# A change to a kernel

A Trainium2 kernel in Tile. Each change is traced through the code before it is run; then its result is given, and at the end why.

## The inputs

From the reference program:

~~~python
D_MODEL = 1024
BATCH = 1
SEQ = 1024
DEPTH = 2
DEC_BATCH = 8
DEC_SEQ = 1
PAST_LEN = 8192
PAGE_SIZE = 128
N_MIXERS = 2
N_CONV_LAYERS = (DEPTH + 1) // 2
N_RWKV_LAYERS = DEPTH // 2
N_META = 16
CONV_WIDTH = 31
CONV_BUF = CONV_WIDTH - 1
HEAD_SIZE = 64
N_HEADS = D_MODEL // HEAD_SIZE
D_FF = 4 * D_MODEL
DECAY_LORA = 64
AAA_LORA = 64
GATE_LORA = 128
RMS_EPS = 1e-6
LN_EPS = 1e-5
GN_EPS = 64e-5
L2_EPS = 1e-12
kernel_name = "hybrid_conformer_conv_rwkv7_step"
_drawn_inputs = setup_inputs
def setup_inputs(seed: int = 0) -> dict:
    key = jax.random.key(seed)
    ks = iter(jax.random.split(key, 64))
    D = D_MODEL
    NC = N_CONV_LAYERS
    NR = N_RWKV_LAYERS
    def nrm(shape, scale):
        return jax.random.normal(next(ks), shape, jnp.float32) * scale
    def uni(shape, lo, hi):
        return jax.random.uniform(next(ks), shape, jnp.float32, lo, hi)
    return {
        "x_prompt": nrm((BATCH, SEQ, D), 1.0),
        "x_sample": nrm((DEC_BATCH, DEC_SEQ, D), 1.0),
        "state_conv": nrm((NC, DEC_BATCH, CONV_BUF, D), 0.5),
        "state_shift": nrm((NR, DEC_BATCH, D), 1.0),
        "state_wkv": nrm((NR, DEC_BATCH, N_HEADS, HEAD_SIZE, HEAD_SIZE), 0.3),
        "meta_tokens": nrm((N_META, D), 1.0),
        "norm_mix": 1.0 + nrm((DEPTH, D), 0.05),
        "norm_mlp": 1.0 + nrm((DEPTH, D), 0.05),
        "norm_final": 1.0 + nrm((D,), 0.05),
        "conv_w_pw1": nrm((NC, D, 2 * D), D ** -0.5),
        "conv_b_pw1": nrm((NC, 2 * D), 0.02),
        "conv_w_dw": nrm((NC, CONV_WIDTH, D), CONV_WIDTH ** -0.5),
        "conv_b_dw": nrm((NC, D), 0.02),
        "conv_ln_g": 1.0 + nrm((NC, D), 0.05),
        "conv_ln_b": nrm((NC, D), 0.02),
        "conv_w_pw2": nrm((NC, D, D), D ** -0.5),
        "conv_b_pw2": nrm((NC, D), 0.02),
        "rwkv_x_mix": uni((NR, 6, D), 0.0, 1.0),
        "rwkv_w_r": nrm((NR, D, D), D ** -0.5),
        "rwkv_w_k": nrm((NR, D, D), D ** -0.5),
        "rwkv_w_v": nrm((NR, D, D), D ** -0.5),
        "rwkv_w_o": nrm((NR, D, D), D ** -0.5),
        "rwkv_w0": uni((NR, D), -3.0, 1.0),
        "rwkv_w1": nrm((NR, D, DECAY_LORA), 0.5 * D ** -0.5),
        "rwkv_w2": nrm((NR, DECAY_LORA, D), 0.5 * DECAY_LORA ** -0.5),
        "rwkv_a0": nrm((NR, D), 0.1),
        "rwkv_a1": nrm((NR, D, AAA_LORA), 0.5 * D ** -0.5),
        "rwkv_a2": nrm((NR, AAA_LORA, D), 0.5 * AAA_LORA ** -0.5),
        "rwkv_g1": nrm((NR, D, GATE_LORA), D ** -0.5),
        "rwkv_g2": nrm((NR, GATE_LORA, D), GATE_LORA ** -0.5),
        "rwkv_k_k": 0.85 + nrm((NR, D), 0.05),
        "rwkv_k_a": 1.0 + nrm((NR, D), 0.05),
        "rwkv_r_k": nrm((NR, N_HEADS, HEAD_SIZE), 0.1),
        "rwkv_gn_g": 1.0 + nrm((NR, D), 0.05),
        "rwkv_gn_b": nrm((NR, D), 0.02),
        "w_mlp_in": nrm((DEPTH, D, D_FF), D ** -0.5),
        "w_mlp_out": nrm((DEPTH, D_FF, D), D_FF ** -0.5),
    }
def setup_inputs(seed=0):
    import zlib
    import numpy as np
    out = dict(_drawn_inputs(seed))
    spreads = {}
    factors = {'conv_b_pw1': 2.681, 'conv_ln_b': 3.063, 'rwkv_gn_g': 3.55, 'rwkv_gn_b': 8.0}
    for name, (base, spread) in spreads.items():
        noise = np.random.default_rng([zlib.crc32(name.encode()), seed]).standard_normal(out[name].shape)
        drawn = base * np.exp(spread * noise) if base else spread * noise
        out[name] = __import__('jax').numpy.asarray(drawn.astype(out[name].dtype))
    for name, factor in factors.items():
        out[name] = (out[name] * factor).astype(out[name].dtype)
    return out
~~~

## The kernel

This version passes the check below. Parts that the changes do not touch are left out, as marked.

~~~python
from contextlib import ExitStack
from itertools import chain
import concourse.bass as bass
import concourse.tile as tile
from concourse import mybir
from concourse.masks import make_identity
F32 = mybir.dt.float32
F32R = mybir.dt.float32r
BF16 = mybir.dt.bfloat16
AF = mybir.ActivationFunctionType
ALU = mybir.AluOpType
AX = mybir.AxisListType
PSUM = bass.MemoryType.PSUM
P = 128
D = 1024
KT = D // P
# ... lines 17 to 22 left out
CW = 31
CB = CW - 1
HS = 64
# ... lines 26 to 29 left out
N1 = 272
CHUNKS = [(1, 4), (5, 4), (9, 4), (13, 4)]
N2 = 344
# ... lines 33 to 39 left out
def hybrid_step(tc, x_prompt, x_sample, state_conv, state_shift, state_wkv, meta_tokens,
# ... lines 41 to 50 left out
    with ctx:
        def pool(stack, name, bufs, **kw):
            return stack.enter_context(tc.tile_pool(name=name, bufs=bufs, reuse_waits="tile", **kw))
        consts = pool(ctx, "consts", 1)
        ident = consts.tile([P, P], F32, name="ident")
        make_identity(nc, ident)
        ones_d = consts.tile([P, P], F32, name="ones_d")
        nc.vector.memset(ones_d, 1.0 / D)
        eps_t = consts.tile([P, 4], F32, name="eps_t")
# ... lines 60 to 74 left out
        d_dec = dram.tile([6, DEC, D], F32, name="d_dec")
        d_yd = dram.tile([DEC, D], F32, name="d_yd")
        vecs = [
# ... lines 78 to 84 left out
            ("w0", rwkv_w0.rearrange("l (k p) -> (l k) p", p=P)),
            ("a0", rwkv_a0.rearrange("l (k p) -> (l k) p", p=P)),
            ("x_mix", rwkv_x_mix.rearrange("l j (k p) -> (l j k) p", p=P)),
            ("k_k", rwkv_k_k.rearrange("l (k p) -> (l k) p", p=P)),
# ... lines 89 to 94 stand in the diff
        for name, ap in vecs:
            n = ap.shape[0]
            if nrow // P != (nrow + n - 1) // P:
# ... lines 98 to 103 left out
        def vec(name, i):
            c = col[name] + i
            return pvec[:, c:c + 1]
        cur = {}
        def open_tmp(stack, nmax, tag, bufs=3, **kw):
            cur["n"] = nmax
            cur["tmp"] = pool(stack, f"tmp{tag}", bufs, **kw)
            cur["stat"] = pool(stack, f"stat{tag}", 1, **kw)
        def stat(name, tag, bufs, w=None):
            return cur["stat"].tile([P, w or cur["n"]], F32, name=name, tag=tag, bufs=bufs)
        def open_weights(stack, raw_bufs, bufs, tag):
            if raw_bufs:
                cur["raw"] = pool(stack, f"wraw{tag}", raw_bufs)
            cur["wsp"] = pool(stack, f"wsp{tag}", 1)
            cur["bufs"] = bufs
        def split(hi, lo, src, eng_lo):
            nc.scalar.copy(hi, src)
            eng_lo.tensor_sub(lo, src, hi.bitcast(F32))
        def load_raw(src, shape, name):
            a, b = shape
            raw = cur["raw"].tile([P, 8 * P], F32, name=f"{name}_raw", tag="raw")
            nc.sync.dma_start(raw[:, :a * b].rearrange("p (a b) -> p a b", a=a), src)
            return raw
        def load_w(src, shape, name, eng_lo, tag="w", raw=None):
            a, b = shape
            if raw is None:
                raw = load_raw(src, shape, name)
# ... lines 131 to 154 left out
        def bank(name, tag="mm"):
            return cur[tag].tile([P, 512], F32, name=name, tag=tag)
        def dense(w, act, n, name, fill=None):
            ps = bank(f"ps_{name}")
            for k in range(KT):
                mm3(ps[:, :n], (w[0][:, k, :], w[1][:, k, :]), (act[0][:, k, :n], act[1][:, k, :n]), k == 0, k == KT - 1)
                if fill and k == KT // 2 - 1:
                    fill()
            return ps
        def new_act(pl, name, nmax, tag="act"):
            return (pl.tile([P, KT, nmax], F32R, name=f"{name}_h", tag=f"{tag}h"),
# ... lines 166 to 175 stand in the diff
                        d = tt(f"sq_{name}{k}", "t1") if j else acc
                        nc.scalar.activation(d[:, :n], src[:, k, :n], AF.Square)
                        d = d[:, :n]
                    else:
                        d = src[:, k, :n]
# ... lines 181 to 191 stand in the diff
            nc.scalar.activation(sd[:, :n], ps[:, :n], AF.Sqrt, bias=eps_t[:, eps_i:eps_i + 1])
            rs = stat(f"rs_{name}", tag, bufs)
            nc.vector.reciprocal(rs[:, :n], sd[:, :n])
            return rs
        def mlp_in(pl, hv, n, layer, name):
            ah, al = new_act(pl, name, cur["n"])
            for k in range(KT):
                g = vec("norm_mlp", layer * KT + k)
# ... lines 200 to 207 stand in the diff
            calls = [0]
            def fill():
                calls[0] += 1
                for i, (it, n) in enumerate(its):
                    while seen[i] < n * calls[0] / points:
# ... lines 213 to 218 stand in the diff
            hid = {}
            def inp(j):
                w = load_col(w_in, j, f"wi{layer}_{groups[0][0]}_{j}", eng_w, "wi")
                for gn, hv, n, ah, al, rs in groups:
                    if j % 2 == 0:
# ... lines 224 to 234 stand in the diff
                for gn, hv, n, ah, al, rs in groups:
                    hh, hl = hid.pop((gn, b))
                    for m in range(KT):
# ... lines 238 to 244 stand in the diff
                inp(j)
                b, last = divmod(j - lag, 2)
                if b >= 0 and last:
                    out(b)
                if fill:
                    fill()
# ... lines 251 to 258 stand in the diff
            residp = [pool(l0, "resid00", 1)]
            cur["raw"] = pool(l0, "wraw0", 3)
            open_tmp(l0, N0, "0")
            residp.append(pool(l0, "resid01", 1))
            open_weights(l0, 0, {"wi": 3, "wo": 3}, 0)
            u = [upool.tile([P, KT, CB + N0], F32, name=f"u{g}") for g in range(3)]
            udec = upool.tile([P, KT, DEC], F32, name="udec")
            nc.gpsimd.memset(u[0][:, :, :CB], 0.0)
            h = {}
            def prompt_of(g):
                return min(G0[g][0] + G0[g][1], NP_TOK) - G0[g][0]
# ... lines 270 to 285 left out
            def load_x(pl, g):
                tiles = []
                for i, (c, w, parts) in enumerate(segments(g)):
# ... lines 289 to 291 left out
                    junk = pl.tile([P, D], BF16, name=f"xj{g}_{i}", tag="xj", bufs=1)
                    ss = stat(f"ss{g}_{i}", "ss", 4, 4)
# ... lines 294 to 298 left out
            def load_vecs(tiles):
                for i in tiles:
                    st = cur["raw"].tile([P, D], F32, name=f"stg{i}", tag="raw")[:, :P]
# ... lines 302 to 305 left out
                    pt = bank("ptp")
                    nc.tensor.transpose(pt[:, :P], st, ident)
                    nc.vector.tensor_copy(pvec[:, i * P:(i + 1) * P], pt[:, :P])
            def load_dw():
                wst = cur["raw"].tile([P, D], F32, name="wst", tag="raw")[:CW, :]
                nc.scalar.dma_start(wst, conv_w_dw.rearrange("l w c -> (l w) c"))
                pt = bank("ptw")
# ... lines 313 to 358 left out
            def conv(g):
                n, ug = prompt_of(g), u[g]
                for pair in range(0, KT, 2):
                    ms = (pair, pair + 1)
                    acc = {m: psc.tile([P, 512], F32, name=f"cv{g}_{m}", tag="cv") for m in ms}
                    for j in range(CW):
                        for m in ms:
                            if j == 0:
                                nc.vector.tensor_scalar(acc[m][:, :n], ug[:, m, 0:n], wdw[:, m, 0:1], vec("b_dw", m),
                                                        op0=ALU.mult, op1=ALU.add)
                            else:
                                nc.vector.scalar_tensor_tensor(acc[m][:, :n], ug[:, m, j:j + n], wdw[:, m, j:j + 1],
                                                               acc[m][:, :n], op0=ALU.mult, op1=ALU.add)
                        if j % 2:
                            yield 1
                    for m in ms:
                        nc.scalar.copy(ug[:, m, CB:CB + n], acc[m][:, :n])
            def conv_dec(c, c_col):
                sd = [decp.tile([P, D], F32, name=f"sdec{i}", tag="st", bufs=2)[:4 * CB, :] for i in range(2)]
                for i in range(2):
                    nc.sync.dma_start(sd[i], state_conv[0, 4 * i:4 * i + 4].rearrange("b w d -> (b w) d"))
                yield 1
                for m in range(KT):
                    win = decp.tile([P, DEC, CW], F32, name=f"win{m}", tag="win")
                    ps = bank(f"pw{m}", "x")
                    for i in range(2):
                        nc.tensor.transpose(ps[:, i * 4 * CB:(i + 1) * 4 * CB], sd[i][:, m * P:(m + 1) * P],
                                            ident[:4 * CB, :4 * CB])
                    nc.scalar.copy(win[:, :, :CB], ps[:, :DEC * CB].rearrange("p (b w) -> p b w", b=DEC))
                    nc.gpsimd.tensor_copy(win[:, :, CB:CW], udec[:, m, :].unsqueeze(2))
                    nc.vector.tensor_mul(win, win, wdw[:, m:m + 1, :].broadcast_to([P, DEC, CW]))
                    rd = decp.tile([P, DEC], F32, name=f"rd{m}", tag="rd")
                    nc.vector.tensor_reduce(rd, win, axis=AX.X, op=ALU.add)
                    nc.scalar.activation(c[:, m, c_col:c_col + DEC], rd, AF.Identity, bias=vec("b_dw", m))
                    yield 1
                for q in range(DEC):
                    i, b = divmod(q, 4)
                    nc.sync.dma_start(o_conv_sample[0, q, 0:CB - 1, :], sd[i][b * CB + 1:(b + 1) * CB, :])
                yield 1
            def conv_states():
                st = decp.tile([P, D], F32, name="cst", tag="st", bufs=2)
                sdn = decp.tile([P, D], F32, name="csd", tag="st", bufs=2)
                last = prompt_of(2)
                for half in range(2):
                    ps = bank(f"pcs{half}", "x")
                    pd = bank(f"pcd{half}", "x")
                    for q in range(4):
                        m = half * 4 + q
                        nc.tensor.transpose(ps[:CB, q * P:(q + 1) * P], u[2][:, m, last:last + CB], ident)
                        nc.tensor.transpose(pd[:DEC, q * P:(q + 1) * P], udec[:, m, :], ident)
                    nc.scalar.copy(st[:CB, half * 512:(half + 1) * 512], ps[:CB, :])
                    nc.scalar.copy(sdn[:DEC, half * 512:(half + 1) * 512], pd[:DEC, :])
                    yield 1
                nc.sync.dma_start(o_conv_prompt[0, 0], st[:CB, :])
                nc.sync.dma_start(o_conv_sample[0, :, CB - 1, :], sdn[:DEC, :])
# ... lines 414 to 419 stand in the diff
                parts = mean_parts(c, n, f"mu{g}", False)
                yield MW
                mu = mean_bcast(parts, n, f"mu{g}")
                yield 1
                for k in range(KT):
                    nc.vector.tensor_sub(c[:, k, :n], c[:, k, :n], mu[:, :n])
                yield 1
                parts = mean_parts(c, n, f"va{g}", True)
                yield MW
                rs = rstd_of(mean_bcast(parts, n, f"va{g}"), n, 1, f"ln{g}")
                yield 1
                ah, al = ln_act[g] = new_act(actp[0], f"ln{g}", N0)
                for k in range(KT):
                    t = tt(f"ln{g}_{k}", "t2")
                    nc.vector.tensor_mul(t[:, :n], c[:, k, :n], rs[:, :n])
                    s = tt(f"sl{g}_{k}", "t1")
                    nc.scalar.activation(s[:, :n], t[:, :n], AF.Silu, scale=vec("ln_g", k), bias=vec("ln_b", k))
                    split(ah[:, k, :n], al[:, k, :n], s[:, :n], nc.gpsimd)
                    yield 1
# ... lines 439 to 445 left out
            def norm_out(g):
                c0, n = G0[g]
                hv = h[g][:, :, :n]
                nc.sync.dma_start(d_h[:, :, c0:c0 + n], hv)
                parts = mean_parts(hv, n, f"d{g}", True)
                yield MW
                rs = rstd_of(mean_bcast(parts, n, f"d{g}"), n, 0, f"d{g}")
                yield 1
                for k in range(KT):
                    nc.vector.scalar_tensor_tensor(hv[:, k, :], hv[:, k, :], vec("norm_mix", KT + k), rs[:, :n],
                                                   op0=ALU.mult, op1=ALU.mult)
                    yield 1
                nc.sync.dma_start(d_hn[:, :, c0:c0 + n], hv)
            def post(g):
# ... lines 460 to 462 left out
                    nc.sync.dma_start(h[g][:, :, :n], d_x2)
                pw2(g, ln_act[g])
                hv = h[g][:, :, :n]
# ... lines 466 to 479 stand in the diff
                    pass
# ... lines 481 to 487 stand in the diff
                    tl = load_x(xin, g)
                    act = new_act(actp[(g + 1) % 2], f"hn{g}", N0)
                    transpose_x(g, tl, *act)
                    if g == 0:
                        load_dw()
                    pw1(g, act, fill if g else lambda: None)
                    if g == 0:
                        load_vecs(range(1, ntile))
                zt = xin.tile([P, D], F32, name="zt", tag="xt")[:, :KT * HS].rearrange("p (k t) -> p k t", k=KT)
# ... lines 497 to 500 left out
            hidp = pool(l0, "hidp0", 2)
            decp = pool(l0, "decw", 1)
            for _ in rest:
# ... lines 504 to 509 left out
        masks = pool(lm, "masks", 1)
# ... lines 511 to 545 left out
        hmean = masks.tile([P, P], F32, name="hmean")
# ... lines 547 to 551 left out
        cur["mm"] = pool(lm, "psum1", 4, space=PSUM)
        cur["x"] = pool(lm, "psx1", 1, space=PSUM)
        cur["w"] = pool(lm, "psw", 3, space=PSUM)
# ... lines 555 to 557 left out
        open_tmp(ld, N1, "1", 3, side="right")
        PB = [32 * (p // 2) + 2 * (p % 2) for p in range(KT)]
        hsel = masks.tile([P, PB[-1] + P], F32, name="hsel")
        nc.vector.memset(hsel, 0.0)
# ... lines 562 to 568 stand in the diff
            for q in range(2):
                nc.vector.memset(hs[HALF[q], :P].rearrange("p (i r) -> p i r", r=32)[:, :, 2 * o + q:2 * o + q + 1], 1.0)
            pt = bank(f"pth{o}", "x")
            nc.tensor.transpose(pt[:, :P], hs[:, :P], ident)
# ... lines 573 to 579 stand in the diff
        hvec = lambda b, p: half[:, (b == "a0") * KT + p:(b == "a0") * KT + p + 1]
        wc = masks.tile([P, KT, NCH], F32, name="wc")
        ddec = masks.tile([P, KT, 6, DEC], F32, name="ddec")
        omka = masks.tile([P, KT], F32, name="omka")
        nc.vector.tensor_scalar(omka, pvec[:, col["k_a"]:col["k_a"] + KT], -1.0, 1.0, op0=ALU.mult, op1=ALU.add)
        hnp = pool(ld, "hnp", 1)
        open_weights(ld, 3, {"w": 4}, "d")
        mixp = pool(ld, "mixp", 10)
        lorap = pool(ld, "lorap", 1)
        pr = pool(ld, "pr", 1)
        def open_ep(stack, bufs, tag):
            for name in ("ey", "ebv", "egt", "eq"):
                cur[name] = pool(stack, name + tag, bufs if name != "eq" else 1)
# ... lines 593 to 599 left out
        def prepare(g):
            c0, n = G1[g]
            npr = min(c0 + n, NP_TOK) - c0
            nm = lambda s, *a: f"{s}{g}" + "".join(f"_{x}" for x in a)
# ... lines 604 to 615 left out
                sst = cur["raw"].tile([P, D], F32, name="sst", tag="raw")
# ... lines 617 to 622 left out
                so = cur["raw"].tile([P, D], F32, name="so", tag="raw")
# ... lines 624 to 643 left out
        def mixer_in(g, tick, ahead):
# ... lines 645 to 647 left out
            ch0, ncg = CHUNKS[g]
            nm = lambda s, *a: f"{s}{g}" + "".join(f"_{x}" for x in a)
# ... lines 650 to 677 left out
            lo_ = lambda s: lorap.tile([P, N1], F32R, name=nm(s), tag=s)
            lwa, lg = (lo_("lwah"), lo_("lwal")), (lo_("lgh"), lo_("lgl"))
            def decay_rate():
                lf = lorap.tile([P, N1], F32, name=nm("lf"), tag="lf")
# ... lines 682 to 695 left out
            def t_(name, p, tag=None, bufs=1):
                return pr.tile([P, N1], F32, name=nm(name, p), tag=tag or name, bufs=bufs)
# ... lines 698 to 702 left out
            def second(parts, name):
                raw = cur["raw"].tile([P, D], F32, name=nm(name) + "_raw", tag="raw")
# ... lines 705 to 735 left out
            pn = bank(nm("pn"), "x")
# ... lines 737 to 740 left out
            for p in range(KT):
                both()
                ps = proj(next(wrkv), act, P, f"k{p}", both)
                k_ = t_("st", p + KT, "em", 2)
                nc.scalar.copy(k_[:, :n], ps[:, :n])
                nc.sync.dma_start(d_rk[:, p, 1, c0:c0 + n], k_[:, :n])
                sq = t_("sq", p, "rk", 2)
                nc.scalar.activation(sq[:, :n], ps[:, :n], AF.Square, scale=vec("k_k", p))
                add_pn()
                add_pn = to_pn(p, sq)
                ps = lora2(wg2, p, allp, lg, f"g{p}")
# ... lines 752 to 763 stand in the diff
            both = beside(ahead, (1, 2), VSLOW)
            n16 = lorap.tile([P, 5, KT, 16], F32, name=nm("n16"), tag="n16")
            if g == 0:
                nc.gpsimd.memset(n16[:, 4], 0.0)
            def finish(p, rk, ab, vv):
                def trace():
# ... lines 770 to 777 left out
                    pn_ = bank(nm("nn", p))
                    for c in range(ncg):
                        for q in range(2):
                            for j in range(2):
# ... lines 782 to 788 stand in the diff
                    if g == 0:
                        pm = bank(nm("nm", p))
                        for q in range(2):
                            o = slice(64 * q, 64 * q + META)
                            nc.tensor.matmul(pm[o, :META], ab[HALF[q], 4, 2, :META], ab[HALF[q], 4, 0, :META],
                                             start=True, stop=True, tile_position=(64 * q, 64 * q))
                            nc.vector.tensor_mul(n16[o, 4, p, :], pm[o, :META], nmask[o, 0, :])
                    pb = bank(nm("pk", p))
                    nc.tensor.matmul(pb[:, :n], hsum, rk[:, :n], start=True, stop=True)
                    bv = t_("bv", p, "bv", 2)
                    nc.vector.tensor_mul(bv[:, :n], vv[:, :n], pb[:, :n])
                    return lambda: nc.sync.dma_start(d_bv[:, p, c0:c0 + n], bv[:, :n])
                return trace
            def fetch(p):
                rk2 = pr.tile([P, 2, N1], F32, name=nm("rk2", p), tag="rk2", bufs=2)
# ... lines 804 to 806 left out
            for p, rk2 in ahead_of(fetch):
                both()
                if p == 0:
                    ps = proj(next(wrkv), act, P, f"v{p}", both)
                    wa2 = second([(HALF[0], rwkv_w2[0]), (HALF[1], rwkv_a2[0])], "wa2")
                    norms()
                wa = pr.tile([P, 2, N1], F32, name=nm("wa", p), tag="wa", bufs=2)
                for i, (b, nb) in enumerate((("w", "w0"), ("a", "a0"))):
                    pl = lora2(wa2, p, HALF[i], lwa, f"{b}{p}")
                    nc.scalar.activation(wa[:, i, :n], pl[:, :n], AF.Tanh, scale=0.5, bias=hvec(nb, p))
                nc.scalar.activation(wa[:, :, :n], wa[:, :, :n], AF.Copy, scale=0.5, bias=0.5)
                if p:
                    ps = proj(next(wrkv), act, P, f"v{p}", both)
                vv = t_("vv", p, "vv", 2)
                nc.scalar.copy(vv[:, :n], ps[:, :n])
                later()
# ... lines 823 to 829 stand in the diff
                nc.vector.tensor_tensor_scan(cum[:, :n], smask[:, :n], cum[:, :n], 0.0, op0=ALU.mult, op1=ALU.add)
                em = t_("em", p, "em", 2)
                nc.scalar.activation(em[:, :n], cum[:, :n], AF.Exp, scale=DECAY_SCALE)
                ex = pr.tile([P, 5, HS + 1], F32, name=nm("ex", p), tag="ex", bufs=2)
                nc.gpsimd.memset(ex[:, :, 0:1], 1.0)
                nc.scalar.activation(ex[:, :ncg, 1:], cols(cum, segs[0]), AF.Exp, scale=-DECAY_SCALE)
                short = (0, META) if g == 0 else (npr, n)
                sw_ = short[1] - short[0]
                if sw_:
                    nc.scalar.activation(ex[:, 4, 1:1 + sw_], cum[:, short[0]:short[1]], AF.Exp, scale=-DECAY_SCALE)
                nc.scalar.copy(wc[:, p, ch0:ch0 + ncg], ex[:, :ncg, HS:HS + 1].rearrange("p c o -> p (c o)"))
                if g == 0:
                    nc.scalar.copy(wc[:, p, 0:1], ex[:, 4, META:META + 1])
                am = t_("am", p, "am", AMB)
                nc.scalar.activation(am[:, :n], av[:, :n], AF.Identity, scale=vec("k_a", p), bias=omka[:, p:p + 1])
                bb = t_("bb", p)
# ... lines 846 to 873 left out
        st = {"done": -1, "ready": -1, "credit": 0.0}
        for name, shape in (("sv", [P, KT, 2, HS]), ("uv", [P, KT, 2, HS]), ("vf", [P, KT, 2, HS])):
            st[name] = wk.tile(shape, F32, name=name)
# ... lines 877 to 890 left out
                o = wk.tile([P, 16, 16], F32, name=f"tt{c}_{j}", tag="tt")[:B, :j, :wd]
# ... lines 892 to 897 left out
        def chunk(c):
# ... lines 899 to 963 left out
            def quads(name, pairs, lhs, rhs):
                ps = bank(f"{name}{c}", "w")
                for p in range(KT):
                    for i, o in pairs:
                        nc.tensor.matmul(ps[Q[o], p * 32:(p + 1) * 32], lhs(i, p), rhs(i, p), start=True, stop=True,
                                         tile_position=(32 * i, 32 * o))
# ... lines 970 to 1018 left out
            else:
                fs = w_([P, KT, HS], "fs", "w1")
                nc.vector.tensor_add(fs, kv(ps), sw)
                fo = w_([P, KT, HS], "fo", "sw")
                pt = bank("pfs", "w")
                for p in range(KT):
                    for q in range(2):
                        nc.tensor.matmul(pt[HALF[q], p * HS:(p + 1) * HS], fs[HALF[q], p, :], ident[HALF[q], HALF[q]],
                                         start=True, stop=True)
                nc.scalar.copy(flat(fo), pt)
                nc.sync.dma_start(o_wkv_prompt[0, 0].rearrange("(k q) v c -> (q v) k c", q=2), fo)
        CHUNK_WAIT = 46.0
        def recurrence():
            for c in range(NCH):
                if c == 0:
                    yield from inverses(0, 1)
                if c % 4 == 1:
                    yield from inverses(c, 2)
                if c % 4 == 2:
                    yield from inverses(c + 1, 2)
# ... lines 1039 to 1045 stand in the diff
                st["credit"] -= next(rec)
            st["credit"] = min(st["credit"], 0)
        def decode_step():
            with ExitStack() as s:
                dk = pool(s, "dk", 1)
                for q in range(4):
                    pt = bank(f"pdd{q}", "x")
                    for i in range(2):
                        nc.tensor.transpose(pt[:6 * DEC, i * P:(i + 1) * P],
                                            ddec[:, 2 * q + i].rearrange("p i b -> p (i b)"), ident)
                    dst = tt(f"dst{q}", "t2")[:6 * DEC, :256]
                    nc.scalar.copy(dst, pt[:6 * DEC, :256])
# ... lines 1058 to 1064 left out
                HV = HS // 16
                s_in = state_wkv[0].rearrange("b h v k -> (b h) v k")
                s_out = o_wkv_sample[0].rearrange("b h v k -> (b h) v k")
                rows = lambda t: t[:, :HV * HS].rearrange("p (v k) -> p v k", k=HS)
                for hv in range(HS // HV):
                    vs = slice(hv * HV, (hv + 1) * HV)
                    S = rows(cur["ey"].tile([P, N2], F32, name=f"Sdec{hv}", tag="ey"))
# ... lines 1072 to 1089 left out
                pt = bank("pyd", "x")
# ... lines 1091 to 1099 left out
        def norm_gate(g):
            lo, n = G2[g]
            for p in range(KT):
                y, bv, gt, sq = (cur[tag].tile([P, N2], F32, name=f"{tag}{g}_{p}", tag=tag)[:, :n] for tag in ("ey", "ebv", "egt", "eq"))
                for t, src in ((y, d_y), (bv, d_bv), (gt, d_g)):
                    nc.sync.dma_start(t, src[:, p, lo:lo + n])
                yield 3
                ps = bank(f"em{g}{p}", "w")
                nc.tensor.matmul(ps[:, :n], hmean, y, start=True, stop=True)
                nc.vector.tensor_sub(y, y, ps[:, :n])
                nc.scalar.activation(sq, y, AF.Square)
                yield 1.5
                ps = bank(f"ev{g}{p}", "w")
                nc.tensor.matmul(ps[:, :n], hmean, sq, start=True, stop=True)
                nc.scalar.activation(sq, ps[:, :n], AF.Sqrt, bias=eps_t[:, 2:3])
                nc.vector.reciprocal(sq, sq)
                nc.vector.tensor_mul(y, y, sq)
                nc.scalar.activation(y, y, AF.Identity, scale=vec("gn_g", p), bias=vec("gn_b", p))
                nc.vector.tensor_add(y, y, bv)
                nc.vector.tensor_mul(y, y, gt)
# ... lines 1120 to 1126 stand in the diff
            if st["done"] >= NEED[0]:
                next(ng0, None)
        for g in range(4):
# ... lines 1130 to 1151 stand in the diff
                lo, n = G2[g]
                h1 = hl[g] = residp.tile([P, KT, N2], F32, name=f"h1_{g}", tag="h")
                nc.sync.dma_start(h1[:, :, :n], d_h[:, :, lo:lo + n])
                z = new_act(actp, f"z{g}", N2)
                for p in range(KT):
                    t = tt(f"zr{g}{p}", "t1")
                    nc.sync.dma_start(t[:, :n], d_z[:, p, lo:lo + n])
                    split(z[0][:, p, :n], z[1][:, p, :n], t[:, :n], nc.vector)
                for m in range(KT):
                    ps = dense(load_col(rwkv_w_o[0], m, f"wo{g}_{m}", nc.gpsimd, "wi"), z, n, f"oo{g}_{m}", fill)
                    nc.vector.tensor_add(h1[:, m, :n], h1[:, m, :n], ps[:, :n])
# ... lines 1163 to 1210 stand in the diff
                ah, al, rs = mlp_in(actp, hv, n, 1, f"m1{g}")
                mlp(1, [(str(g), hv, n, ah, al, rs)], hidp, 1, nc.gpsimd, nc.vector, fill)
                for _ in rest:
                    pass
            for _ in final(2):
                pass
        lw.close()
_INS = ['x_prompt', 'x_sample', 'state_conv', 'state_shift', 'state_wkv', 'meta_tokens',
        'norm_mix', 'norm_mlp', 'norm_final', 'conv_w_pw1', 'conv_b_pw1', 'conv_w_dw', 'conv_b_dw',
# ... lines 1220 to 1226 left out
def kernel(**inputs):
# ... lines 1228 to 1232 left out
    for name in _INS:
        a = _np.ascontiguousarray(inputs[name])
        arrays[f"in_{name}_dram"] = a
        args.append(nc.dram_tensor(f"in_{name}_dram", a.shape, mybir.dt.from_np(a.dtype), kind="ExternalInput").ap())
    for i, (shape, dtype) in enumerate(_OUTS):
        dt = mybir.dt.from_np(_np.dtype(dtype))
        args.append(nc.dram_tensor(f"out_{i}_dram", shape, dt, kind="ExternalOutput").ap())
# ... lines 1240 to 1243 left out
~~~

## The check

Each version is built for the chip and then run in the instruction-level simulator with its race detector on. The run must end, and the outputs must be finite and agree with the reference within bounds. A version can fail by a data race, a semaphore race, a deadlock, NaN or inf, wrong values, a read of memory that it has not written, or a refusal by the build. The simulator fills memory that was never written with NaN and refuses most reads of bytes that still belong to an earlier tile. Tile gives a tile its slot at its first write; tiles of one tag take their slots in the order in which the code first writes them, while other ready work may be reordered; a deadlock over slots is found when the kernel is built. The race detector takes semaphore waits and drains, with what follows from them, as order. Queue order serves between TensorE's matmuls and transposes, except in the row-tile case below; on another engine it does not order a compute instruction's write after an earlier compute instruction's read, whatever the distance. It also counts as data races, when nothing orders them, two engines on one PSUM bank and 32-partition quadrant, reads included; two matmuls from different row tiles of one tiling mode into one bank and quadrant; and two Pool instructions in which different Q7 cores both read or both write the same 16 partitions, the cores being counted from each operand's start partition. A wait on an engine's compute instruction covers its earlier compute instructions. Most reads of SBUF or PSUM bytes last written under another tensor's name are refused, padding included.

## Change 1, to the kernel above

~~~diff
--- before.py
+++ after.py
@@ -89,6 +89,7 @@
             ("k_a", rwkv_k_a.rearrange("l (k p) -> (l k) p", p=P)),
             ("r_k", rwkv_r_k.rearrange("l (k h) c -> (l k) (h c)", h=2)),
             ("gn_g", rwkv_gn_g.rearrange("l (k p) -> (l k) p", p=P)),
+            ("norm_final", norm_final.rearrange("(k p) -> k p", p=P)),
             ("gn_b", rwkv_gn_b.rearrange("l (k p) -> (l k) p", p=P)),
         ]
         col, nrow = {}, 0
@@ -166,10 +167,10 @@
                     pl.tile([P, KT, nmax], F32R, name=f"{name}_l", tag=f"{tag}l"))
         def tt(name, tag):
             return cur["tmp"].tile([P, cur["n"]], F32, name=name, tag=tag)
-        def mean_parts(src, n, name, square):
+        def mean_parts(src, n, name, square, tag="acc"):
             accs = []
             for i, eng in enumerate((nc.gpsimd, nc.vector)):
-                acc = stat(f"acc_{name}{i}", f"acc{i}", 1)
+                acc = stat(f"acc_{name}{i}", f"{tag}{i}", 1)
                 ks = range(i, KT, 2)
                 for j, k in enumerate(ks):
                     if square:
@@ -181,11 +182,11 @@
                     if j:
                         eng.tensor_add(acc[:, :n], acc[:, :n] if square or j > 1 else src[:, ks[0], :n], d)
                 accs.append(acc)
-            return accs
-        def mean_bcast(accs, n, name):
+            nc.vector.tensor_add(acc[:, :n], acc[:, :n], accs[0][:, :n])
+            return acc
+        def mean_bcast(acc, n, name):
             ps = bank(f"st_{name}", "x")
-            for i, acc in enumerate(accs):
-                nc.tensor.matmul(ps[:, :n], ones_d, acc[:, :n], start=i == 0, stop=i == 1)
+            nc.tensor.matmul(ps[:, :n], ones_d, acc[:, :n], start=True, stop=True)
             return ps
         def rstd_of(ps, n, eps_i, name, tag="rs", bufs=2):
             sd = stat(f"sd_{name}", "sd", 1)
@@ -200,8 +201,18 @@
                 nc.scalar.activation(ah[:, k, :n], hv[:, k, :], AF.Copy, scale=g)
                 nc.vector.scalar_tensor_tensor(al[:, k, :n], hv[:, k, :], g, ah[:, k, :n].bitcast(F32),
                                                op0=ALU.mult, op1=ALU.subtract)
-            rs = rstd_of(mean_bcast(mean_parts(hv, n, name, True), n, name), n, 0, name, "rsm", 2)
+            with tc.high_priority(offset=HP):
+                rs = rstd_of(mean_bcast(mean_parts(hv, n, name, True), n, name), n, 0, name, "rsm", 2)
             return ah, al, rs
+        def ranked(offset, gen):
+            it = iter(gen)
+            while True:
+                with tc.high_priority(offset=offset):
+                    try:
+                        wait = next(it)
+                    except StopIteration:
+                        return
+                yield wait
         def filler(points, *streams):
             its = [(chain.from_iterable(gens), n) for gens, n in streams]
             seen = [0.0] * len(its)
@@ -213,6 +224,9 @@
                         seen[i] += next(it, n + 1)
             return fill, chain.from_iterable(it for it, _ in its)
         MLP_POINTS = 6 * DFF // P
+        HP = 0
+        HA = 0
+        HR = 0
         def mlp(layer, groups, hid_pool, lag, eng_w, eng_h, fill=None):
             w_in, w_out = w_mlp_in[layer], w_mlp_out[layer]
             nj = DFF // P
@@ -224,11 +238,12 @@
                         hid[gn, j // 2] = [hid_pool.tile([P, 2, cur["n"]], F32R, name=f"h{q}{layer}{gn}_{j}", tag=f"h{q}") for q in "hl"]
                     hh, hl = hid[gn, j // 2]
                     ps = dense(w, (ah, al), n, f"in{layer}_{j}_{gn}", fill)
-                    r = tt(f"r{layer}_{j}_{gn}", "t1")
-                    nc.vector.scalar_tensor_tensor(r[:, :n], ps[:, :n], 0.0, rs[:, :n], op0=ALU.max, op1=ALU.mult)
-                    s = tt(f"s{layer}_{j}_{gn}", "t2")
-                    nc.scalar.activation(s[:, :n], r[:, :n], AF.Square)
-                    split(hh[:, j % 2, :n], hl[:, j % 2, :n], s[:, :n], eng_h)
+                    with tc.high_priority(offset=HR):
+                        r = tt(f"r{layer}_{j}_{gn}", "t1")
+                        nc.vector.scalar_tensor_tensor(r[:, :n], ps[:, :n], 0.0, rs[:, :n], op0=ALU.max, op1=ALU.mult)
+                        s = tt(f"s{layer}_{j}_{gn}", "t2")
+                        nc.scalar.activation(s[:, :n], r[:, :n], AF.Square)
+                        split(hh[:, j % 2, :n], hl[:, j % 2, :n], s[:, :n], eng_h)
             def out(b):
                 w = [load_w(w_out[j * P:(j + 1) * P, :].rearrange("p (k c) -> p k c", c=P), (KT, P),
                             f"wo{layer}_{groups[0][0]}_{j}", eng_w, "wo") for j in (2 * b, 2 * b + 1)]
@@ -238,7 +253,8 @@
                         ps = bank(f"out{layer}_{b}_{gn}_{m}")
                         for i in range(2):
                             mm3(ps[:, :n], (w[i][0][:, m, :], w[i][1][:, m, :]), (hh[:, i, :n], hl[:, i, :n]), i == 0, i == 1)
-                        nc.vector.tensor_add(hv[:, m, :], hv[:, m, :], ps[:, :n])
+                        with tc.high_priority(offset=HA):
+                            nc.vector.tensor_add(hv[:, m, :], hv[:, m, :], ps[:, :n])
                         if fill:
                             fill()
             for j in range(nj):
@@ -251,8 +267,8 @@
             for b in range((nj - 1 - lag + 1) // 2, nj // 2):
                 out(b)
         with ExitStack() as l0:
-            cur["mm"] = pool(l0, "psum0", 4, space=PSUM)
-            cur["x"] = pool(l0, "psx0", 2, space=PSUM)
+            cur["mm"] = pool(l0, "psum0", 5, space=PSUM)
+            cur["x"] = pool(l0, "psx0", 1, space=PSUM)
             psc = pool(l0, "psc", 2, space=PSUM)
             upool = pool(l0, "upool", 1)
             actp = [pool(l0, f"actp0{i}", 1) for i in range(2)]
@@ -414,6 +430,9 @@
                 yield 1
             ln_act = {}
             MW = 4
+            CV = 0
+            CV0 = 0
+            LN = 0
             def ln_silu(g):
                 n = G0[g][1]
                 c = u[g][:, :, CB:]
@@ -466,14 +485,14 @@
                 ah, al, rs = mlp_in(actp[1], hv, n, 0, f"m0{g}")
                 gens, cnt = [], 0
                 if g:
-                    gens.append(norm_out(g - 1))
+                    gens.append(ranked(CV, norm_out(g - 1)))
                     cnt += KT + 1 + MW
                 if g < 2:
-                    gens += [conv(g + 1), ln_silu(g + 1)]
+                    gens += [ranked(CV, conv(g + 1)), ranked(LN, ln_silu(g + 1))]
                     cnt += 15 * KT // 2 + 2 + 2 * MW + KT
                 streams = [(gens, cnt)]
                 if g == 0:
-                    streams.append(([conv_states(), conv_dec(u[2][:, :, CB:], prompt_of(2))], KT + 5))
+                    streams.append(([ranked(CV, chain(conv_states(), conv_dec(u[2][:, :, CB:], prompt_of(2))))], KT + 5))
                 fill, rest = filler(MLP_POINTS, *streams)
                 mlp(0, [(str(g), hv, n, ah, al, rs)], hidp, 1, nc.gpsimd, nc.vector, fill)
                 for _ in rest:
@@ -481,7 +500,7 @@
             with ExitStack() as s:
                 EARLY = 1.1
                 xin = pool(s, "xin", 3)
-                fill, rest = filler(8 * KT, ([conv(0), ln_silu(0)], EARLY * (15 * KT // 2 + 2 + 2 * MW + KT)))
+                fill, rest = filler(8 * KT, ([ranked(CV0, conv(0)), ranked(CV0, ln_silu(0))], EARLY * (15 * KT // 2 + 2 + 2 * MW + KT)))
                 for g in range(3):
                     if g < 2:
                         h[g] = residp[(g + 1) % 2].tile([P, KT, N0], F32, name=f"h0_{g}", tag="h")
@@ -562,7 +581,7 @@
         for q in range(2):
             nc.vector.memset(hsel[HALF[q], PB[-1] + q:PB[-1] + q + 1], 1.0)
         head_sel = lambda p: hsel[:, PB[-1] - PB[p]:PB[-1] - PB[p] + P]
-        hspread = masks.tile([P, 2, P], F32, name="hspread")
+        hspread = masks.tile([P, 2, P], F32R, name="hspread")
         for o in range(2):
             hs = tt(f"hs{o}", "t2")
             nc.vector.memset(hs[:, :P], 0.0)
@@ -573,7 +592,9 @@
             nc.scalar.copy(hspread[:, o, :], pt[:, :P])
         def spread(ps, r, p):
             rows = slice(32 * (p // 2), 32 * (p // 2) + 32)
-            nc.tensor.matmul(ps, hspread[rows, p % 2, :], r[rows], start=True, stop=True, tile_position=(rows.start, 0))
+            for i, part in enumerate(r):
+                nc.tensor.matmul(ps, hspread[rows, p % 2, :], part[rows], start=i == 0, stop=i == 1,
+                                 tile_position=(rows.start, 0))
         half = masks.tile([P, 2 * KT], F32, name="half")
         for i, b in enumerate(("w0", "a0")):
             nc.vector.tensor_scalar(half[:, i * KT:(i + 1) * KT], pvec[:, col[b]:col[b] + KT], 0.5, None, op0=ALU.mult)
@@ -752,12 +773,14 @@
                 gt = t_("gt", p, "vv", 2)
                 nc.scalar.copy(gt[:, :n], ps[:, :n])
                 nc.sync.dma_start(d_g[:, p, c0:c0 + n], gt[:, :n])
-            r16 = lorap.tile([P, N1], F32, name=nm("r16"), tag="r16")
+            r16 = lorap.tile([P, N1], F32, name=nm("r16"), tag="lf")
+            r16p = [lo_("r16" + q)[:, :n] for q in "hl"]
             def norms():
                 add_pn()
                 nc.vector.tensor_scalar(r16[:, :n], pn[:, :n], L2_EPS * L2_EPS, None, op0=ALU.max)
                 nc.scalar.activation(r16[:, :n], r16[:, :n], AF.Sqrt)
                 nc.vector.reciprocal(r16[:, :n], r16[:, :n])
+                split(*r16p, r16[:, :n], nc.vector)
             for _ in aside:
                 pass
             act = mixed(3)
@@ -782,7 +805,7 @@
                                 o, js = 64 * q + 32 * j, slice(32 * j, 32 * j + 32)
                                 nc.tensor.matmul(pn_[o:o + 32, c * 32:(c + 1) * 32], ab[HALF[q], c, 2, js], ab[HALF[q], c, 0, js],
                                                  start=True, stop=True, tile_position=(64 * q, o))
-                    nd = t_("nd", p)[:, :ncg * 32].rearrange("p (c t) -> p c t", t=32)
+                    nd = pr.tile([P, 4, 32], F32, name=nm("nd", p), tag="nd")[:, :ncg]
                     nc.vector.tensor_mul(nd, pn_[:, :ncg * 32].rearrange("p (c t) -> p c t", t=32),
                                          nmask.rearrange("p b t -> p (b t)").unsqueeze(1).broadcast_to([P, ncg, 32]))
                     nc.vector.tensor_reduce(n16[:, :ncg, p, :], nd.rearrange("p c (b t) -> p c t b", b=2), axis=AX.X, op=ALU.add)
@@ -823,7 +846,7 @@
                 later = late()
                 rp, kp = rk2[:, 0, :], rk2[:, 1, :]
                 pb = bank(nm("pb", p), "x")
-                spread(pb[:, :n], r16[:, :n], p)
+                spread(pb[:, :n], r16p, p)
                 kk = t_("kk", p)
                 nc.vector.scalar_tensor_tensor(kk[:, :n], kp[:, :n], vec("k_k", p), pb[:, :n], op0=ALU.mult, op1=ALU.mult)
                 cum, av = wa[:, 0, :], wa[:, 1, :]
@@ -1039,7 +1062,12 @@
                 yield from chunk(c)
                 st["done"] = c
                 yield 2.5
-        rec = recurrence()
+        RC = 0
+        RE = 0
+        NG = 0
+        FN = 0
+        PP = 0
+        rec = ranked(RC, recurrence())
         def advance(wait, last):
             st["credit"] += wait
             while st["credit"] > 0 and st["done"] < last:
@@ -1120,7 +1148,7 @@
                 nc.sync.dma_start(d_z[:, p, lo:lo + n], y)
                 yield 3
         NEED = [min(-(-(lo + n - META) // HS), NCH - 1) for lo, n in G2]
-        ng0 = norm_gate(0)
+        ng0 = ranked(NG, norm_gate(0))
         PACE = [0, 2.4, 2.4, 2.0]
         def tick(g, slow):
             advance(PACE[g] * slow, st["ready"])
@@ -1130,22 +1158,20 @@
             if g == 0:
                 for _ in prepare(0):
                     pass
-            mixer_in(g, lambda slow=1.0: tick(g, slow), prepare(g + 1) if g < 3 else iter(()))
+            mixer_in(g, lambda slow=1.0: tick(g, slow), ranked(PP, prepare(g + 1)) if g < 3 else iter(()))
         carry["tail"]()
         advance(CHUNK_WAIT * NCH, NEED[0])
         for _ in ng0:
             pass
         ld.close()
         with ExitStack() as l1:
+            open_weights(l1, 3, {"wi": 3, "wo": 3}, "f")
             open_tmp(l1, N2, "2", 3)
-            open_weights(l1, 3, {"wi": 3, "wo": 3}, "f")
             residp = pool(l1, "resid1", 2)
             actp = pool(l1, "actp1", 1)
             hidp = pool(l1, "hidp1", 2)
             open_ep(l1, 2, "f")
             outp = pool(l1, "outp", 1)
-            gfin = outp.tile([P, D], F32, name="gfin")
-            nc.gpsimd.dma_start(gfin, norm_final.unsqueeze(0).broadcast_to([P, D]))
             hl = {}
             LASTA, NGA, NGB, FA, FB = 12, 180, 200, 1, 1.3
             def mixer_out(g, fill):
@@ -1163,48 +1189,59 @@
                     fill()
             def final(g):
                 lo, n = G2[g]
-                for i in range(0, n, P):
+                hv = hl[g][:, :, :n]
+                acc = mean_parts(hv, n, f"f{g}", True, "facc")
+                yield 3
+                for k in range(KT):
+                    nc.scalar.activation(hv[:, k, :], hv[:, k, :], AF.Copy, scale=vec("norm_final", k))
+                    if k == 3:
+                        yield 2
+                starts = range(0, n, P)
+                ps = bank(f"fs{g}", "x")
+                for j, i in enumerate(starts):
+                    w = min(P, n - i)
+                    nc.tensor.matmul(ps[:w, j:j + 1], acc[:, i:i + w], ones_d[:, 0:1], start=True, stop=True)
+                ss = stat(f"os{g}", "os", 1, 4)
+                nt = len(starts)
+                nc.scalar.activation(ss[:, :nt], ps[:, :nt], AF.Sqrt, bias=eps_t[:, 0:1])
+                nc.vector.reciprocal(ss[:, :nt], ss[:, :nt])
+                yield 2
+                for j, i in enumerate(starts):
                     w = min(P, n - i)
                     c = lo - META + i
                     np_ = max(0, min(w, SEQ - c))
-                    ss = stat(f"os{g}_{i}", "os", 2, 6)
-                    pts = []
+                    ot = (outp if g < 2 else cur["raw"]).tile([P, D], F32, name=f"ot{g}_{i}", tag="raw")
                     for hf in range(2):
-                        pt = bank(f"pf{g}{i}{hf}", "w")
+                        pt = bank(f"pf{g}{i}{hf}", "w" if g < 2 or hf else "mm")
                         for q in range(4):
-                            nc.tensor.transpose(pt[:w, q * P:(q + 1) * P], hl[g][:, hf * 4 + q, i:i + w], ident)
-                        pts += [pt[:w, :256], pt[:w, 256:]]
-                    for q, pt in enumerate(pts):
-                        junk = cur["ey"].tile([P, N2], F32, name=f"oj{g}_{i}_{q}", tag="ey")
-                        nc.scalar.activation(junk[:w, :256], pt, AF.Square, accum_out=ss[:w, q:q + 1])
-                    yield 3
-                    nc.vector.tensor_reduce(ss[:w, 4:5], ss[:w, 0:4], axis=AX.X, op=ALU.add)
-                    nc.scalar.activation(ss[:w, 5:6], ss[:w, 4:5], AF.Sqrt, scale=1.0 / D, bias=eps_t[:w, 0:1])
-                    nc.vector.reciprocal(ss[:w, 4:5], ss[:w, 5:6])
-                    for q, pt in enumerate(pts):
-                        cs = slice(q * 256, (q + 1) * 256)
-                        ot = cur[("ebv", "egt")[q % 2]].tile([P, N2], F32, name=f"ot{g}_{i}_{q}", tag=("ebv", "egt")[q % 2])[:, :256]
-                        nc.vector.scalar_tensor_tensor(ot[:w], pt, ss[:w, 4:5], gfin[:w, cs], op0=ALU.mult, op1=ALU.mult)
-                        if np_:
-                            nc.sync.dma_start(o_y_prompt[0, c:c + np_, cs], ot[:np_, :])
-                        if np_ < w:
-                            nc.sync.dma_start(o_y_sample.rearrange("b t d -> (b t) d")[:, cs], ot[np_:w, :])
+                            nc.tensor.transpose(pt[:w, q * P:(q + 1) * P], hv[:, hf * 4 + q, i:i + w], ident)
+                        cs = slice(hf * 512, (hf + 1) * 512)
+                        if hf:
+                            nc.scalar.activation(ot[:w, cs], pt[:w, :], AF.Copy, scale=ss[:w, j:j + 1])
+                        else:
+                            nc.vector.tensor_scalar(ot[:w, cs], pt[:w, :], ss[:w, j:j + 1], None, op0=ALU.mult)
+                    if np_:
+                        nc.sync.dma_start(o_y_prompt[0, c:c + np_, :], ot[:np_, :])
+                    if np_ < w:
+                        nc.sync.dma_start(o_y_sample.rearrange("b t d -> (b t) d"), ot[np_:w, :])
                     yield 5
             def until(last):
                 while st["done"] < last:
-                    yield next(rec)
+                    with tc.high_priority(offset=RE):
+                        wait = next(rec)
+                    yield wait
             def after(last, gen):
                 while st["done"] < last:
                     yield 1
                 yield from gen
             for g, (c0, n) in enumerate(G2):
                 if g == 0:
-                    streams = [([until(LASTA)], FA * CHUNK_WAIT * (LASTA - st["done"])), ([after(NEED[1], norm_gate(1))], NGA)]
+                    streams = [([until(LASTA)], FA * CHUNK_WAIT * (LASTA - st["done"])), ([ranked(NG, after(NEED[1], norm_gate(1)))], NGA)]
                 elif g == 1:
                     streams = [([until(NCH - 1)], FB * CHUNK_WAIT * (NCH - 1 - st["done"])),
-                               ([final(0), decode_step(), after(NEED[2], norm_gate(2))], NGB)]
+                               ([ranked(FN, chain(final(0), decode_step())), ranked(NG, after(NEED[2], norm_gate(2)))], NGB)]
                 else:
-                    streams = [([final(1)], 24)]
+                    streams = [([ranked(FN, final(1))], 24)]
                 fill, rest = filler(2 * KT + MLP_POINTS, *streams)
                 mixer_out(g, fill)
                 hv = hl[g][:, :, :n]
~~~

### Trace

1. The hunks, in order.
- `vecs` gains `norm_final`, 8 rows, before `gn_b`; `col`, `pvec`.
- `mean_parts` takes a `tag`, adds the two accumulators on VectorE and returns one; `mean_bcast` issues one matmul into an "x" bank.
- `ranked` and `tc.high_priority` wrap traced code; every offset (`HP`, `HA`, `HR`, `CV`, `CV0`, `LN`, `RC`, `RE`, `NG`, `FN`, `PP`) is 0.
- `psum0` 4 to 5, `psx0` 2 to 1.
- `hspread` becomes F32R; `spread` issues two matmuls over `r16p`.
- `r16` moves to tag "lf"; new tags "r16h", "r16l"; `nd` becomes `[P, 4, 32]`.
- Pool order in `l1` swapped; `gfin` removed.
- `final` rewritten: tags "facc0/1", "os", "raw", banks "x", "w", "mm".

2. `vecs`. With `KT = 8` the new entry has 8 rows and shifts `gn_b` by 8. The loop tests `nrow // P != (nrow + n - 1) // P` for a straddle, and all reads go through `col[name]`. The sizing of `pvec` and `ntile` is in left-out lines.

3. `mean_parts`. After the loop `acc` is the VectorE accumulator (k = 1, 3, 5, 7) and `accs[0]` the GpSimd one (k = 0, 2, 4, 6). Both are written over `[:, :n]`, and the add reads `[:, :n]`. The matmul with `ones_d` (1/D) then gives the same mean, in a single group with `start=True, stop=True`. Both SBUF inputs start at partition 0.

4. Layer-0 PSUM: 5 + 1 + 2 (`psc`) = 8 banks, as before. Does anything hold two "x" tiles with one slot? In `conv_states`, `ps = bank(f"pcs{half}", "x")` and `pd = bank(f"pcd{half}", "x")` are both named first. The code writes `ps` q=0, `pd` q=0, `ps` q=1, up to q=3, then copies each out. `ps` is first written first and takes the slot. `pd` q=0 waits for the release of `ps`, which follows the three other `ps` transposes and the `st` copy. Those depend on `u[2]` and `ident` only, not on `pd`. They are ready work that Tile may reorder ahead of `pd`, so the slot frees: pcs0, pcd0, pcs1, pcd1 in turn. No cycle forms.

5. Other "x" users in layer 0. In `ln_silu`, `mu` is held across `yield 1`, while the second stream may trace `conv_dec`'s `pw{m}`. The release of `mu` needs the eight `tensor_sub` on `c`, which read nothing from `pw{m}`. `pw{m}` is released by one ScalarE copy into `win`. The chain is serial but acyclic.

6. Priorities. `ranked` enters the context around `next(it)` only and yields the same `wait`, so the trace order and filler counts are unchanged. The removed `gfin` DMA had no reader left.

7. `hspread` and `spread`. It is written by `nc.scalar.copy(hspread[:, o, :], pt[:, :P])`, the same ScalarE write into F32R that `split` does for `hi`; its values are 0 and 1. Both matmul operands are F32R. For p = 0, rows 0:32; p = 3, rows 32:64; p = 7, rows 96:128. Hi and lo share one row tile and one group into `pb`, with `start` on the first. `split(*r16p, ...)` writes all 128 partitions over `[:, :n]` inside `norms()`, called at `p == 0` before the first `spread`.

8. Tag "lf", one slot. `lf{g}` belongs to `decay_rate`; `r16` is first written in `norms()`, after `for _ in aside: pass`. `r16` is now released after `split`, which needs only `pn` and the "r16h/l" slots, freed by the previous group's p = 7 `spread`. The readers of `lf` are left out. `nd` shrinks to 512 bytes and `ncg` is 4 in every `CHUNKS` entry. Net growth is one 1088-byte tag minus 576 bytes; the total cannot be formed.

9. `final`, first part. `mean_parts(hv, n, ..., True, "facc")` squares `hv` on ScalarE, then the Copy with `scale=vec("norm_final", k)` rewrites `hv` in place on the same engine. Tile tracks that write after read on tile `h1_{g}`. The mean comes from unscaled values, which is right.

10. The token count. `N2 = 344`; the sequence is 1024 prompt tokens plus 8 samples, 1032 = 3 × 344, or 1048 with the 16 meta tokens. The definition of `G2` is left out, but `n` is at most 344. All three widths being multiples of 128 would give at most 3 × 256 = 768, below 1032. At least one group therefore has a tail. For n = 344: `starts` = 0, 128, 256; `w` = 128, 128, 88; `nt` = 3.

11. What is written in `ps = bank(f"fs{g}", "x")`? `nc.tensor.matmul(ps[:w, j:j + 1], acc[:, i:i + w], ones_d[:, 0:1], ...)` writes column 0 on partitions 0:128, column 1 on 0:128, column 2 on 0:88. Each has `start=True`; the Trainium skill's page "PSUM — Partial Sum Buffer" states that this clears bits and not data, so earlier columns survive. The same page says that inactive partitions of a written quadrant keep their data untouched. Partitions 88:128 of column 2 get no write under the name `fs{g}`.

12. What is read? `nc.scalar.activation(ss[:, :nt], ps[:, :nt], AF.Sqrt, bias=eps_t[:, 0:1])` covers all 128 partitions and columns 0:3. The old code sliced `ss[:w, ...]` and `pt[:w]`; the new line has no `:w`, and no memset precedes it. `psx1` has one slot, already used by `pth{o}`, whose transpose `pt[:, :P]` wrote 128 partitions, and later by `pn`, `pb` and `st_` tiles. `mean_bcast` in `mlp_in` for that group wrote `ps[:, :n]` on all partitions of this bank earlier. So column 2, partitions 88:128 hold bytes last written under another tile's name. The simulator refuses that read. It does not matter that the later uses take only `ss[:w, j:j + 1]`.

13. Is the bank different? `cur["x"]` is set by `pool(lm, "psx1", 1, space=PSUM)` and no printed line in `l1` resets it. The fault holds on every schedule, at the first `final` with a tail; with widths of 344 that is `final(0)`, during group 1.

14. Remainder of `final`. `ot[:w, cs]` is written for both halves before the DMAs read `ot[:np_]` and `ot[np_:w]`. Each `pt` has one reader, VectorE for hf = 0 and ScalarE for hf = 1, in separate tiles and so separate banks. `outp` holds 4 KiB as `gfin` did; "facc0/1" add 2752 bytes. For g = 2 `ot` is `[P, D]`, the size of the "raw" tag. The one-column fp32 matmul output fits one bank; on a minimum width the Trainium skill does not say.

15. Weighing. Steps 4, 5 and 8 show no slot cycle in the printed lines. A build refusal over space or the F32R operands is possible but not shown, and would come first. The certain fault is step 12: the Sqrt reads 40 partitions of a PSUM column that `fs{g}` never wrote and an earlier tile did. The run should stop there with a refused read.

Verdict before the run: it reads memory that it has not written, or goes out of bounds (chance of passing: 6 in 100).

### Result

The version read memory that it had not written, or went out of bounds.

~~~text
RuntimeError: Attempt to read data for psum tensor fs0_26748 (id: 1367) accessed memory that's potentially conflicting with
  - st_m10_22950 (line 157, 
~~~

## Trying a fix

Step 12 found this fault: `fs0` in the message is the bank of `final(0)`, and `st_m10` is the mean bank that `mlp_in` names for group 0 of layer 1, earlier in the one "x" slot. The message is cut after line 157. The unsliced `reciprocal` shares the slip, so both need `w` partitions per column.

~~~diff
--- before.py
+++ after.py
@@ -1203,7 +1203,8 @@
                     nc.tensor.matmul(ps[:w, j:j + 1], acc[:, i:i + w], ones_d[:, 0:1], start=True, stop=True)
                 ss = stat(f"os{g}", "os", 1, 4)
-                nt = len(starts)
-                nc.scalar.activation(ss[:, :nt], ps[:, :nt], AF.Sqrt, bias=eps_t[:, 0:1])
-                nc.vector.reciprocal(ss[:, :nt], ss[:, :nt])
+                for j, i in enumerate(starts):
+                    w = min(P, n - i)
+                    nc.scalar.activation(ss[:w, j:j + 1], ps[:w, j:j + 1], AF.Sqrt, bias=eps_t[:w, 0:1])
+                    nc.vector.reciprocal(ss[:w, j:j + 1], ss[:w, j:j + 1])
                 yield 2
                 for j, i in enumerate(starts):
~~~

Each Sqrt now reads exactly the partitions that its column's matmul wrote, and each reciprocal reads exactly what the Sqrt wrote; the later uses take the same `ss[:w, j:j + 1]`. No tile, slot or byte is added. The run had already reached `final(0)`, so the build accepted the space and the F32R operands. What remains is a fault hidden behind the stop: a race, or values in the rest of `final`, where the printed lines show none. Chance of passing: 87 in 100.

The patched version passed the check.

The run confirms that reads cut to each column's `w` partitions end the refusal and that nothing behind it fails; the patched version was not run on a chip. It removes the refused read itself, without added order between tiles; the rows of `ss` that are used get the same values as before. It gives up the single Sqrt and reciprocal over `:nt`. "The unsliced `reciprocal` shares the slip" is false: the Sqrt wrote all of `ss[:, :nt]`. The reciprocal needs `:w` once the Sqrt is cut.

## Why change 1 failed

The deciding rule is the check's: most reads of SBUF or PSUM bytes last written under another tensor's name are refused, and this Sqrt's read is one of them. A `start=True` matmul does not refresh the rest of the bank, by the rule of the Trainium skill's page "PSUM — Partial Sum Buffer" that the trace cites. Before the change, `final` sliced every such read by `:w`.

On a chip the stale values would reach only rows of `ss` beyond `w`, which `ss[:w, j:j + 1]` never uses, so by the code only the checker objects (not run).

The trace in hindsight. Steps 11 and 12 decided it, and both hold. Step 10 took n = 344 with `G2` left out; the message confirms that group 0 has a tail, not its width. Steps 2, 8 and 13 rested in part on left-out lines. The failing version was built and ran as far as `final(0)`, which settles the doubts on slot cycles (steps 4, 5, 8), space and the F32R operands; the patched version keeps those lines and passed.

To carry over. When per-tile operations sliced by `:w` are merged into one instruction over all columns of a PSUM tile, compare the partitions it reads with those the last, short matmul wrote; a reused bank holds the earlier tile's bytes there.
